# Router scoring and top-two expert selection: expert-major logits transposed back, and pairwise ranking within each group

A Trainium2 kernel in raw Bass, reviewed for correctness before it was run.

## The reference

~~~python
import jax, jax.numpy as jnp
from jax import lax
import numpy as np
D_MODEL = 1024
BATCH = 1
SEQ = 512
DEPTH = 2
LRU_WIDTH = 512
LRU_BLOCKS = 8
LRU_BLOCK = LRU_WIDTH // LRU_BLOCKS
CONV_WIDTH = 4
LRU_C = 8.0
MLA_HEADS = 4
QK_NOPE = 128
QK_ROPE = 64
QK_HEAD = QK_NOPE + QK_ROPE
V_HEAD = 128
Q_LORA = 768
KV_LORA = 256
MLA_WIDTH = MLA_HEADS * V_HEAD
MIX_WIDTH = LRU_WIDTH + MLA_WIDTH
IN_WIDTH = 2 * LRU_WIDTH + Q_LORA + KV_LORA + QK_ROPE
ROPE_BASE = 10000.0
Q_BLOCK = 128
N_EXPERTS = 16
N_GROUPS = 4
EXPERTS_PER_GROUP = N_EXPERTS // N_GROUPS
TOP_K = 2
D_EXPERT = 512
MOE_BLOCK = 128
DN_ALPHA = (2 * DEPTH) ** 0.25
DN_BETA = (8 * DEPTH) ** -0.25
EPS = 1e-6
kernel_name = 'hybrid_rglru_mla_moe_deepnorm'
def layer_norm(x, g, b):
    xf = x.astype(jnp.float32)
    mu = jnp.mean(xf, axis=-1, keepdims=True)
    var = jnp.mean(jnp.square(xf - mu), axis=-1, keepdims=True)
    return ((xf - mu) * lax.rsqrt(var + EPS) * g.astype(jnp.float32) + b.astype(jnp.float32)).astype(x.dtype)
def rms_norm(x, g):
    xf = x.astype(jnp.float32)
    ms = jnp.mean(xf * xf, axis=-1, keepdims=True)
    return (xf * lax.rsqrt(ms + EPS) * g.astype(jnp.float32)).astype(x.dtype)
def rope(x, pos):
    half = QK_ROPE // 2
    inv = ROPE_BASE ** (-jnp.arange(half, dtype=jnp.float32) / half)
    ang = pos.astype(jnp.float32)[:, None] * inv[None, :]
    cos = jnp.cos(ang)[None, :, None, :]
    sin = jnp.sin(ang)[None, :, None, :]
    xf = x.astype(jnp.float32)
    x1, x2 = xf[..., :half], xf[..., half:]
    return jnp.concatenate([x1 * cos - x2 * sin, x1 * sin + x2 * cos], axis=-1).astype(x.dtype)
def rg_lru_group(u, gate_in, conv_w, conv_b, w_rgate, b_rgate, w_igate, b_igate, lru_lambda):
    bsz, seq, _ = u.shape
    xc = lax.conv_general_dilated(u, conv_w[:, None, :], window_strides=(1,),
                                  padding=[(CONV_WIDTH - 1, 0)],
                                  dimension_numbers=('NWC', 'WIO', 'NWC'),
                                  feature_group_count=LRU_WIDTH) + conv_b
    xb = xc.reshape(bsz, seq, LRU_BLOCKS, LRU_BLOCK)
    r = jax.nn.sigmoid(jnp.einsum('bsnc,ncd->bsnd', xb, w_rgate) + b_rgate).reshape(bsz, seq, LRU_WIDTH)
    i = jax.nn.sigmoid(jnp.einsum('bsnc,ncd->bsnd', xb, w_igate) + b_igate).reshape(bsz, seq, LRU_WIDTH)
    log_a = (-LRU_C * r.astype(jnp.float32)) * jax.nn.softplus(-lru_lambda.astype(jnp.float32))
    a = jnp.exp(log_a)
    drive = jnp.sqrt(-jnp.expm1(2.0 * log_a)) * (i * xc).astype(jnp.float32)
    def combine(left, right):
        a1, b1 = left
        a2, b2 = right
        return a1 * a2, a2 * b1 + b2
    _, h = lax.associative_scan(combine, (a, drive), axis=1)
    return h.astype(u.dtype) * jax.nn.gelu(gate_in)
def causal_block_attention(q, k, v):
    bsz, seq, nh, dk = q.shape
    nb = seq // Q_BLOCK
    qb = q.reshape(bsz, nb, Q_BLOCK, nh, dk).transpose(1, 0, 2, 3, 4)
    k_pos = jnp.arange(seq)
    def one_block(args):
        qi, bi = args
        s = jnp.einsum('bqhd,bkhd->bhqk', qi, k, preferred_element_type=jnp.float32)
        q_pos = bi * Q_BLOCK + jnp.arange(Q_BLOCK)
        s = jnp.where(k_pos[None, :] <= q_pos[:, None], s, -jnp.inf)
        p = jax.nn.softmax(s, axis=-1)
        return jnp.einsum('bhqk,bkhd->bqhd', p.astype(v.dtype), v)
    out = lax.map(one_block, (qb, jnp.arange(nb)))
    return out.transpose(1, 0, 2, 3, 4).reshape(bsz, seq, nh * V_HEAD)
def mla_group(q_lat, kv_lat, k_rope_raw, q_norm_g, w_q_up, kv_norm_g, w_kv_up, pos):
    bsz, seq, _ = q_lat.shape
    q = jnp.einsum('bsr,rhd->bshd', rms_norm(q_lat, q_norm_g), w_q_up)
    q = jnp.concatenate([q[..., :QK_NOPE], rope(q[..., QK_NOPE:], pos)], axis=-1)
    kv = jnp.einsum('bsr,rhd->bshd', rms_norm(kv_lat, kv_norm_g), w_kv_up)
    k_nope, v = kv[..., :QK_NOPE], kv[..., QK_NOPE:]
    k_pe = rope(k_rope_raw[:, :, None, :], pos)
    k = jnp.concatenate([k_nope, jnp.broadcast_to(k_pe, (bsz, seq, MLA_HEADS, QK_ROPE))], axis=-1)
    return causal_block_attention(q * (QK_HEAD ** -0.5), k, v)
def route(x2, router_w, router_bias):
    n_tok = x2.shape[0]
    s = jax.nn.sigmoid(jnp.einsum('nd,de->ne', x2, router_w, preferred_element_type=jnp.float32))
    s_sel = (s + router_bias.astype(jnp.float32)).reshape(n_tok, N_GROUPS, EXPERTS_PER_GROUP)
    grp_score = jnp.sum(lax.top_k(s_sel, 2)[0], axis=-1)
    best_g = jnp.argmax(grp_score, axis=-1)
    _, local = lax.top_k(s_sel[jnp.arange(n_tok), best_g], TOP_K)
    expert_idx = best_g[:, None] * EXPERTS_PER_GROUP + local
    w = jnp.take_along_axis(s, expert_idx, axis=1)
    return expert_idx, w / jnp.sum(w, axis=-1, keepdims=True)
def moe_ffn(x2, router_w, router_bias, w_exp_gate, w_exp_up, w_exp_down):
    n_tok, d = x2.shape
    n_asg = n_tok * TOP_K
    expert_idx, gates = route(x2, router_w, router_bias)
    flat_e = expert_idx.reshape(-1)
    order = jnp.argsort(flat_e)
    sorted_e = flat_e[order]
    tok = order // TOP_K
    counts = jnp.bincount(flat_e, length=N_EXPERTS)
    padded = (counts + MOE_BLOCK - 1) // MOE_BLOCK * MOE_BLOCK
    pad_end = jnp.cumsum(padded)
    pad_start = pad_end - padded
    start = jnp.cumsum(counts) - counts
    dest = pad_start[sorted_e] + (jnp.arange(n_asg) - start[sorted_e])
    n_blocks = -(-n_asg // MOE_BLOCK) + N_EXPERTS
    buf = jnp.zeros((n_blocks * MOE_BLOCK, d), x2.dtype).at[dest].set(x2[tok])
    block_expert = jnp.minimum(jnp.searchsorted(pad_end, jnp.arange(n_blocks) * MOE_BLOCK, side='right'),
                               N_EXPERTS - 1)
    def expert_block(args):
        xb, e = args
        hb = jax.nn.silu(xb @ w_exp_gate[e]) * (xb @ w_exp_up[e])
        return hb @ w_exp_down[e]
    yb = lax.map(expert_block, (buf.reshape(n_blocks, MOE_BLOCK, d), block_expert))
    y_sorted = yb.reshape(n_blocks * MOE_BLOCK, d)[dest]
    g_sorted = gates.reshape(-1)[order].astype(x2.dtype)
    return jax.ops.segment_sum(y_sorted * g_sorted[:, None], tok, num_segments=n_tok)
def hybrid_layer(x, w_in, conv_w, conv_b, w_rgate, b_rgate, w_igate, b_igate, lru_lambda,
                 q_norm_g, w_q_up, kv_norm_g, w_kv_up, out_norm_g, w_out, ln1_g, ln1_b,
                 router_w, router_bias, w_exp_gate, w_exp_up, w_exp_down, ln2_g, ln2_b):
    bsz, seq, d = x.shape
    pos = jnp.arange(seq)
    z = jnp.einsum('bsd,dc->bsc', x, w_in)
    o1 = LRU_WIDTH
    o2 = 2 * LRU_WIDTH
    o3 = o2 + Q_LORA
    o4 = o3 + KV_LORA
    u, gate_in, q_lat, kv_lat, k_rope_raw = jnp.split(z, [o1, o2, o3, o4], axis=-1)
    lru_out = rg_lru_group(u, gate_in, conv_w, conv_b, w_rgate, b_rgate, w_igate, b_igate, lru_lambda)
    mla_out = mla_group(q_lat, kv_lat, k_rope_raw, q_norm_g, w_q_up, kv_norm_g, w_kv_up, pos)
    mix = jnp.concatenate([rms_norm(lru_out, out_norm_g[:LRU_WIDTH]),
                           rms_norm(mla_out, out_norm_g[LRU_WIDTH:])], axis=-1)
    h = jnp.einsum('bsc,cd->bsd', mix, w_out)
    x = layer_norm(DN_ALPHA * x + h, ln1_g, ln1_b)
    f = moe_ffn(x.reshape(bsz * seq, d), router_w, router_bias, w_exp_gate, w_exp_up, w_exp_down)
    return layer_norm(DN_ALPHA * x + f.reshape(bsz, seq, d), ln2_g, ln2_b)
def setup_inputs(seed: int = 0) -> dict:
    key = jax.random.key(seed)
    ks = jax.random.split(key, 24)
    L, D = DEPTH, D_MODEL
    nrm = lambda k, shape, scale: jax.random.normal(k, shape, jnp.float32) * scale
    x = jax.random.normal(ks[0], (BATCH, SEQ, D), jnp.float32)
    w_in = nrm(ks[1], (L, D, IN_WIDTH), D ** -0.5)
    conv_w = nrm(ks[2], (L, CONV_WIDTH, LRU_WIDTH), CONV_WIDTH ** -0.5)
    conv_b = nrm(ks[3], (L, LRU_WIDTH), 0.02)
    w_rgate = nrm(ks[4], (L, LRU_BLOCKS, LRU_BLOCK, LRU_BLOCK), LRU_BLOCK ** -0.5)
    b_rgate = nrm(ks[5], (L, LRU_BLOCKS, LRU_BLOCK), 0.02)
    w_igate = nrm(ks[6], (L, LRU_BLOCKS, LRU_BLOCK, LRU_BLOCK), LRU_BLOCK ** -0.5)
    b_igate = nrm(ks[7], (L, LRU_BLOCKS, LRU_BLOCK), 0.02)
    a0 = jax.random.uniform(ks[8], (L, LRU_WIDTH), jnp.float32, 0.9, 0.999)
    lru_lambda = jnp.log(a0) - jnp.log1p(-a0)
    q_norm_g = 1.0 + nrm(ks[9], (L, Q_LORA), 0.02)
    w_q_up = nrm(ks[10], (L, Q_LORA, MLA_HEADS, QK_HEAD), Q_LORA ** -0.5)
    kv_norm_g = 1.0 + nrm(ks[11], (L, KV_LORA), 0.02)
    kv_scale = jnp.concatenate([jnp.ones((QK_NOPE,), jnp.float32), jnp.full((V_HEAD,), DN_BETA, jnp.float32)])
    w_kv_up = nrm(ks[12], (L, KV_LORA, MLA_HEADS, QK_NOPE + V_HEAD), KV_LORA ** -0.5) * kv_scale
    out_norm_g = 1.0 + nrm(ks[13], (L, MIX_WIDTH), 0.02)
    w_out = nrm(ks[14], (L, MIX_WIDTH, D), MIX_WIDTH ** -0.5 * DN_BETA)
    ln1_g = 1.0 + nrm(ks[15], (L, D), 0.02)
    ln1_b = nrm(ks[16], (L, D), 0.02)
    router_w = nrm(ks[17], (D, N_EXPERTS), D ** -0.5)
    router_bias = nrm(ks[18], (N_EXPERTS,), 0.01)
    w_exp_gate = nrm(ks[19], (L, N_EXPERTS, D, D_EXPERT), D ** -0.5)
    w_exp_up = nrm(ks[20], (L, N_EXPERTS, D, D_EXPERT), D ** -0.5)
    w_exp_down = nrm(ks[21], (L, N_EXPERTS, D_EXPERT, D), D_EXPERT ** -0.5 * DN_BETA)
    ln2_g = 1.0 + nrm(ks[22], (L, D), 0.02)
    ln2_b = nrm(ks[23], (L, D), 0.02)
    return {'x': x, 'w_in': w_in, 'conv_w': conv_w, 'conv_b': conv_b,
            'w_rgate': w_rgate, 'b_rgate': b_rgate, 'w_igate': w_igate, 'b_igate': b_igate,
            'lru_lambda': lru_lambda, 'q_norm_g': q_norm_g, 'w_q_up': w_q_up,
            'kv_norm_g': kv_norm_g, 'w_kv_up': w_kv_up, 'out_norm_g': out_norm_g, 'w_out': w_out,
            'ln1_g': ln1_g, 'ln1_b': ln1_b, 'router_w': router_w, 'router_bias': router_bias,
            'w_exp_gate': w_exp_gate, 'w_exp_up': w_exp_up, 'w_exp_down': w_exp_down,
            'ln2_g': ln2_g, 'ln2_b': ln2_b}
def reference(x, w_in, conv_w, conv_b, w_rgate, b_rgate, w_igate, b_igate, lru_lambda,
              q_norm_g, w_q_up, kv_norm_g, w_kv_up, out_norm_g, w_out, ln1_g, ln1_b,
              router_w, router_bias, w_exp_gate, w_exp_up, w_exp_down, ln2_g, ln2_b):
    for l in range(DEPTH):
        x = hybrid_layer(x, w_in[l], conv_w[l], conv_b[l], w_rgate[l], b_rgate[l], w_igate[l], b_igate[l],
                         lru_lambda[l], q_norm_g[l], w_q_up[l], kv_norm_g[l], w_kv_up[l], out_norm_g[l],
                         w_out[l], ln1_g[l], ln1_b[l], router_w, router_bias,
                         w_exp_gate[l], w_exp_up[l], w_exp_down[l], ln2_g[l], ln2_b[l])
    return x
_drawn_inputs = setup_inputs
def setup_inputs(seed=0):
    import zlib
    import numpy as np
    out = dict(_drawn_inputs(seed))
    spreads = {}
    factors = {'b_rgate': 8.0, 'b_igate': 7.842, 'q_norm_g': 3.954, 'out_norm_g': 2.841}
    for name, (base, spread) in spreads.items():
        noise = np.random.default_rng([zlib.crc32(name.encode()), seed]).standard_normal(out[name].shape)
        drawn = base * np.exp(spread * noise) if base else spread * noise
        out[name] = __import__('jax').numpy.asarray(drawn.astype(out[name].dtype))
    for name, factor in factors.items():
        out[name] = (out[name] * factor).astype(out[name].dtype)
    return out
~~~

## The kernel before

This version passed the check below.

Parts that the change does not touch are left out, as marked.

~~~python
from contextlib import ExitStack
import concourse.bass as bass
from concourse import mybir
F32 = mybir.dt.float32
F32R = mybir.dt.float32r
I32 = mybir.dt.int32
ALU = mybir.AluOpType
ACT = mybir.ActivationFunctionType
AX = mybir.AxisListType
P = 128
D = 1024
SEQ = 512
DEPTH = 2
LRU = 512
HEADS = 4
ROPE = 64
QK_HEAD = 192
Q_LORA = 768
KV_LORA = 256
N_EXP = 16
N_GRP = 4
F_EXP = 512
EPS = 1e-6
ALPHA = float((2 * DEPTH) ** 0.25)
BIG = 1e30
KB = 1024
TT = SEQ // P
DT = D // P
LT = LRU // P
QT = Q_LORA // P
KT = KV_LORA // P
FT = F_EXP // P
HALF = D // 2
CH = 1024
RA = 4
RING = 12
PAIRS = RING // 2
MAX_BLOCKS = N_EXP - 1 + SEQ * 2 // P
N_IN = QT + KT + 1 + 2 * LT
C_K = N_IN
C_V = C_K + 1
C_Q = C_V + 1
C_OUT = C_Q + 2 * HEADS
N_CHUNK = C_OUT + 8
OUT_ORDER = ((0, 0), (0, 1), (1, 0), (1, 1), (0, 2), (0, 3), (1, 2), (1, 3))
M_K = N_IN
M_V = M_K + HEADS
M_Q = M_V + TT
MIX_STEP = 7
VALUE_STEPS = (7, 9, 13)
RECUR_STEPS = (0, 1, 4, 5)
def chunk_width(n):
    return Q_LORA if C_Q <= n < C_OUT else CH
SQ_GROUPS = (QT, KT, LT, HEADS)
def sq_taken(kappa):
    added = 0
    for n in SQ_GROUPS:
        if kappa < n:
            return added + max(kappa, 1)
        kappa -= n
        added += n - 1
ACT_HI = (0, 1, 2, 4, 5, 6, 8, 9, 10)
POOL_LO = (1, 3, 4, 6, 7)
IDENT, ONES, TRI, DUP, ROT = 0, 128, 256, 384, 512
CMASK = ROT + SEQ
EW = CMASK + P
GW = EW + TT * N_EXP
N_CST = GW + TT * N_GRP
CONV_W, CONV_B, B_R, B_I, LAM = 0, 4 * LT, 5 * LT, 6 * LT, 7 * LT
QG = 8 * LT
OG = QG + QT + KT
N_PAR = OG + DT
def build(nc, a, out):
    with ExitStack() as ctx:
        base = (nc.sbuf_base + 63) // 64 * 64
        def at(kb, name, shape, dt=F32):
            return nc.alloc_sbuf_tensor_at(name, shape, dt, offset=base + int(kb * KB))
        def sem(name):
            return ctx.enter_context(nc.semaphore(name))
        x = at(0, "x", [P, TT, D])
# ... lines 81 to 113 left out
        rt = at(199, "rt", [P, LT, SEQ])
        xg = at(179, "xg", [P, D])
        xb_hi = at(183, "xb_hi", [P, DT, P], F32R)
        xb_lo = at(187, "xb_lo", [P, DT, P], F32R)
        choose = at(191, "choose", [P, TT, P])
        ht_hi = at(191, "ht_hi", [P, FT, P], F32R)
        ht_lo = at(193, "ht_lo", [P, FT, P], F32R)
        sg = at(195, "sg", [P, F_EXP])
        hb = at(197, "hb", [P, F_EXP])
        yb = at(199, "yb", [P, D])
        N_BLK = MAX_BLOCKS + 2
        by_exp = at(199, "by_exp", [P, 2, N_BLK, N_EXP])
        yg = at(82, "yg", [P, 2 * TT, D])
        def hi(j):
            return hi_a[:, j, :] if j < RA else hi_b[:, j - RA, :]
        def lo(j):
            return lo_a[:, j, :] if j < RA else lo_b[:, j - RA, :]
        def raw(j):
            return raw_a[:, j, :] if j < RA else raw_b[:, j - RA, :]
        def f(ap):
            return ap.bitcast(F32)
        def root(t):
            return root_a[:, t, :] if t < 2 else root_b[:, t - 2, :]
        ident = cst[:, IDENT:IDENT + P]
        ones = cst[:, ONES:ONES + P]
# ... lines 139 to 142 left out
        bank = [ctx.enter_context(nc.psum_tensor(f"bank{i}", [P, 512], F32)) for i in range(8)]
        col = [0]
        def cols(n):
            s = small[:, col[0]:col[0] + n]
            col[0] += n
            return s
        eps = cols(1)
        sp_a, sp_b, sp_c, sp_d, sp_e = (cols(LT) for _ in range(5))
        c4, c8 = cols(LT), cols(LT)
        nmax, psum_, pinv = cols(16), cols(16), cols(16)
        stats = [cols(12) for _ in range(TT)]
        mv = [cols(2) for _ in range(TT)]
        std, rstd_t, nmr = cols(TT), cols(TT), cols(TT)
        s_e, sel, masked, pen, oh1, oh2, tmp, use = (cols(TT * N_EXP) for _ in range(8))
        g_a, g_b, g_c, g_d, g_e, g_f = (cols(TT * N_GRP) for _ in range(6))
        t_a, w1, w2, wr = (cols(TT) for _ in range(4))
        gate = cols(2 * TT)
        cnt, nb, cum = (cols(N_EXP) for _ in range(3))
        tot, first, tmp2, dst = sel, pen, masked, use
        iota = cols(P)
        idx = cols(2 * TT).bitcast(I32)
        nblk = cols(N_EXP).bitcast(I32)
        blk0, filled_rows = sel[:, 0:N_BLK], masked[:, 0:N_BLK]
        brows = cols(N_BLK).bitcast(I32)
        dstk = cols(2 * TT)
        assert col[0] < 1024
        xbuf = nc.dram_tensor("xbuf", (MAX_BLOCKS + 2, P, D), F32).ap()
        xrows = xbuf.rearrange("b p d -> (b p) d")
        init, filled = sem("init"), sem("filled")
        scat = sem("scat")
        scat_goal, gath_goal = nc.scalar.alloc_register("scat_goal"), nc.vector.alloc_register("gath_goal")
        pre_in = [sem(f"pre_in{i}") for i in range(RA)]
        pre_goal = nc.scalar.alloc_register("pre_goal")
        names = """par_in gates_in ln1_in ln2_in xt_t xt_h xt_l gemm ev_dve ev_act a_hi a_lo
            sqd sqa sums_q sums_kv rs_std nrm_h nrm_l kdup krd xcd gmm gact ixd tanhd geld sqrtd lrud decd
            sc nm ex pn ptr pte pv mla opd vd stdd lnx lng lnb lnp x1d x1e lg sgd used_d pfx nbd
            chain_d mixs_l mixs_m nz lnm lnm_p chosen rowsd c4d xal
            xg_in xbt hbt sgs hbd xbh xbh2 xbl htt hth htl yev1 yevd yst allst
            sp_abs sp_exp pad""".split()
        S = {n: sem(n) for n in names}
        raw_in = [sem(f"raw_in{i}") for i in range(RA)]
        pair_in = [sem(f"pair_in{i}") for i in range(PAIRS)]
        w_hi = [sem(f"w_hi{j}") for j in range(RING)]
        w_lo = [sem(f"w_lo{j}") for j in range(RING)]
        w_used = [sem(f"w_used{j}") for j in range(RING)]
        gath = [sem(f"gath{i}") for i in range(TT)]
        every = list(S.values()) + raw_in + pair_in + w_hi + w_lo + w_used
        def chunk_freed(n):
            if n < C_K:
# ... lines 192 to 209 left out
        with nc.Block() as block:
            @block.sync
            def _(sp):
                sp.dma_start(x[:, :, :], a["x"][0].rearrange("(i p) d -> p i d", p=P)).then_inc(init, 16)
                sp.dma_start(cst[:, :], a["cst"][:, 0:N_CST]).then_inc(init, 16)
                sp.dma_start(iota, a["cst"][:, N_CST:N_CST + P]).then_inc(init, 16)
                sp.dma_start(rw[:, :], a["rw"][:, :]).then_inc(init, 16)
                sp.dma_start(rb[:, :], a["rb"][:, :]).then_inc(init, 16)
                for n in range(RA):
                    sp.dma_start(raw(n), a["wm"][0, n]).then_inc(pre_in[n], 16)
# ... lines 220 to 228 left out
        with nc.Fori(0, DEPTH) as ly:
            with nc.Block() as block:
                @block.sync
                def _(sp):
                    sp.dma_start(par[:, :], a["par"][bass.ds(ly, 1)].rearrange("l p n -> (l p) n")).then_inc(S["par_in"], 16)
                    sp.dma_start(gatew[:, :, :], a["gw"][bass.ds(ly, 1)].rearrange("l p (t n) -> (l p) t n", n=P)).then_inc(S["gates_in"], 16)
                    for n in range(RA, N_CHUNK):
# ... lines 236 to 238 left out
                        if n < RA + (MAX_BLOCKS + 3) // 2:
                            with sp.If(ly < 1):
                                for b in range(2 * (n - RA), min(2 * (n - RA) + 2, MAX_BLOCKS + 2)):
                                    sp.dma_start(xbuf[b], cst[:, 0:D]).then_inc(filled, 16)
                    sp.wait_ge(S["lrud"], LT)
                    sp.dma_start(lnbc[:, :, :], a["ln"][bass.ds(ly, 1), 0].rearrange("l c d -> (l c) d").partition_broadcast(P)).then_inc(S["ln1_in"], 16)
# ... lines 245 to 250 left out
                    def land(e, pairs):
                        for t in pairs:
                            dst = raw_a[:, 2 * t:2 * t + 2, :] if 2 * t < RA else raw_b[:, 2 * t - RA:2 * t - RA + 2, :]
                            sp.dma_start(dst, a["we"][bass.ds(ly, 1), bass.ds(e, 1), t].rearrange("l e p n -> (l e p) n").rearrange("p (c n) -> p c n", c=2)).then_inc(pair_in[t], 16)
                    one, two = sp.alloc_register("sp_one"), sp.alloc_register("sp_two")
                    sp.reg_mov(one, 1)
# ... lines 257 to 286 left out
                def _(pe):
# ... lines 288 to 358 left out
                    def score(s):
# ... lines 360 to 372 left out
                        nc.tensor.matmul(o[:, 0:w], q[:, HEADS + h, i * P:w], kr[:, 0:w], start=False, stop=False)
                        nc.tensor.matmul(o[:, i * P:w], ident, cmask, start=False, stop=True).then_inc(S["sc"], 1)
                    def values(h):
                        pe.wait_ge(S["pte"], TT * (h + 1))
# ... lines 377 to 397 left out
                    STEPS = HEADS * TT
                    score(0)
                    for s in range(STEPS):
# ... lines 401 to 407 left out
                        if s == MIX_STEP:
                            pe.wait_ge(S["sqa"], QT + KT - 2 + LT - 1)
                            nc.tensor.matmul(bank[7][:, :], ones, acc[:, 0, :], start=True, stop=True).then_inc(S["mixs_l"], 1)
                        if s >= STEPS - 5:
                            early(s - STEPS + 5)
# ... lines 413 to 422 left out
                    pe.wait_ge(S["sqa"], QT + KT - 2 + 2 * (LT - 1))
                    nc.tensor.matmul(bank[6][:, :], ones, acc[:, 1, :], start=True, stop=True).then_inc(S["mixs_m"], 1)
                    project(0, (0, 1), 3).then_inc(S["opd"], 1)
                    pe.wait_ge(S["ex"], STEPS)
# ... lines 427 to 434 left out
                        project(1, (2, 3), i).then_inc(S["opd"], 1)
                    def turn(i):
                        pe.wait_ge(*normed(i))
                        for c in range(DT):
                            m = nc.tensor.transpose(bank[i + c // 4 * 4][:, c % 4 * P:(c % 4 + 1) * P], x[:, i, c * P:(c + 1) * P], ident)
                        m.then_inc(S["x1d"], 1)
                    turn(0)
                    for i in range(TT):
                        if i + 1 < TT:
                            turn(i + 1)
                        pe.wait_ge(S["x1e"], i + 1)
                        for k in range(DT):
                            m = nc.tensor.matmul(bank[i][:, 0:N_EXP], x1t[:, k, i * P:(i + 1) * P], rw[:, k * N_EXP:(k + 1) * N_EXP], start=(k == 0), stop=(k == DT - 1))
                        m.then_inc(S["lg"], 1)
                    pe.wait_ge(S["used_d"], 1)
                    nc.tensor.matmul(bank[4][:, 0:TT * N_EXP], tri, use, start=True, stop=True)
                    nc.tensor.matmul(bank[7][:, 0:TT * N_EXP], ones, use, start=True, stop=True).then_inc(S["pfx"], 1)
                    def turn_x(half, s):
                        for c in range(4 * half, 4 * half + 4):
                            m = nc.tensor.transpose(bank[2 + half][:, c % 4 * P:(c % 4 + 1) * P], xg[:, c * P:(c + 1) * P], ident)
                        m.then_inc(s, 1)
                    g, gm, g16, lap, lapd = (pe.alloc_register(n) for n in ("pe_g", "pe_gm", "pe_g16", "pe_lap", "pe_lapd"))
                    pe.reg_mov(g, 1)
                    pe.reg_mov(gm, 0)
                    pe.reg_mov(g16, 16)
                    pe.reg_mov(lap, 2)
                    pe.reg_mov(lapd, 2)
                    def down():
                        pe.wait_ge(S["yevd"], gm)
                        pe.wait_ge(S["htl"], gm)
                        for j in range(8, RING):
                            pe.wait_ge(w_lo[j], lapd)
                            for half in range(2):
                                m = mm3(bank[5 + half][:, :], ht_hi[:, j - 8, :], ht_lo[:, j - 8, :], hi(j)[:, half * HALF:(half + 1) * HALF], lo(j)[:, half * HALF:(half + 1) * HALF], j == 8, j == RING - 1)
                            m.then_inc(w_used[j], 1)
                    pe.wait_ge(S["chosen"], 1)
                    pe.wait_ge(S["sgd"], TT)
                    for c in range(DT):
                        for i in range(TT):
                            m = nc.tensor.matmul(bank[2 + c // 4][:, c % 4 * P:(c % 4 + 1) * P], x[:, i, c * P:(c + 1) * P], choose[:, i, :], start=(i == 0), stop=(i == TT - 1))
                        if c % 4 == 3:
                            m.then_inc((S["xbt"], S["hbt"])[c // 4], 1)
                    with pe.Fori(0, N_EXP) as e:
                        blocks = pe.value_load(nblk[0:1, bass.ds(e, 1)], min_val=1, max_val=TT)
                        with pe.Fori(0, blocks):
                            pe.wait_ge(S["xbl"], g)
                            for side in range(2):
                                for j in range(4 * side, 4 * side + 4):
                                    pe.wait_ge(w_lo[j], lap)
# ... lines 484 to 503 left out
                def _(act):
                    def split(n):
# ... lines 506 to 511 left out
                        nc.scalar.activation(hi(n % RA)[:, 0:w], raw(n % RA)[:, 0:w], ACT.Copy).then_inc(S["a_hi"], 1)
                    def upper(tile, src):
                        nrm[0] += 1
                        act.wait_ge(S["nz"], nrm[0])
                        nc.scalar.activation(n_hi[:, tile, :], src, ACT.Copy).then_inc(S["nrm_h"], 1)
                    def square(kappa, src):
                        if kappa >= 2:
# ... lines 519 to 532 left out
                    for n in range(N_IN):
# ... lines 534 to 546 left out
                        if QT + KT + 4 <= n < QT + KT + 4 + QT // 2:
                            for k in range(2):
                                tile = 2 * (n - QT - KT - 4) + k
                                upper(tile, z_lat[:, tile, :])
                    def leave(m, dst, scale=1.0):
                        act.wait_ge(S["gemm"], m + 1)
                        nc.scalar.activation(dst, bank[m % 2][:, :], ACT.Copy, scale=scale).then_inc(S["ev_act"], 1)
                    def gates(t):
                        act.wait_ge(S["gmm"], 2 * t + 1)
                        nc.scalar.activation(rt[:, t, :], bank[4][:, :], ACT.Sigmoid, bias=par[:, B_R + t:B_R + t + 1]).then_inc(S["gact"], 1)
                        act.wait_ge(S["gmm"], 2 * t + 2)
                        nc.scalar.activation(z_u[:, t, 3:3 + SEQ], bank[5][:, :], ACT.Sigmoid, bias=par[:, B_I + t:B_I + t + 1]).then_inc(S["gact"], 1)
                        if t == 0:
                            act.wait_ge(S["c4d"], 1)
                            act.wait_ge(S["nrm_l"], QT + KT)
                        act.wait_ge(S["gact"], 2 * t + 2)
# ... lines 563 to 594 left out
                    STEPS = HEADS * TT
                    for s in range(STEPS):
# ... lines 597 to 618 left out
                        if s == MIX_STEP:
                            act.wait_ge(S["mixs_l"], 1)
                            deviation(bank[7], LRU)
                        if s in (MIX_STEP + 2, MIX_STEP + 3):
# ... lines 623 to 629 left out
                    for h in range(HEADS - 2, HEADS):
                        act.wait_ge(S["mla"], h + 1)
                        square(QT + KT + LT + h, q[:, h, :])
                    act.wait_ge(S["mixs_m"], 1)
                    deviation(bank[6], HEADS * P)
                    split(C_OUT + 4)
# ... lines 636 to 640 left out
                    def norm(k):
                        for i in range(TT):
# ... lines 643 to 647 left out
                            nc.scalar.activation(x[:, i, :], x[:, i, :], ACT.Identity, bias=nmr[:, i:i + 1], scale=rstd_t[:, i:i + 1]).then_inc(S["lng"], 1)
                    def upper_0(js):
                        act.wait_ge(S["opd"], 2 + TT)
                        for j in js:
                            act.wait_ge(pair_in[j // 2], 16)
                            nc.scalar.activation(hi(j), raw(j), ACT.Copy).then_inc(w_hi[j], 1)
                    def transposed_out(i):
                        act.wait_ge(S["x1d"], i + 1)
                        s = slice(i * P, (i + 1) * P)
                        nc.scalar.activation(x1t[:, 0:4, s], bank[i][:, :].rearrange("p (k c) -> p k c", c=P), ACT.Copy)
                        nc.scalar.activation(x1t[:, 4:8, s], bank[4 + i][:, :].rearrange("p (k c) -> p k c", c=P), ACT.Copy).then_inc(S["x1e"], 1)
                    norm(0)
                    for i in range(1, TT):
                        upper_0(range(2 * i - 2, 2 * i))
                        transposed_out(i)
                    upper_0(range(2 * TT - 2, 2 * TT))
                    for i in range(TT):
                        act.wait_ge(S["lg"], i + 1)
                        nc.scalar.activation(s_e[:, i * N_EXP:(i + 1) * N_EXP], bank[i][:, 0:N_EXP], ACT.Sigmoid).then_inc(S["sgd"], 1)
                    upper_0(range(2 * TT, RING))
                    g, gp, gm, gm16, g16, l1x, l2x = (act.alloc_register(n) for n in ("a_g", "a_gp", "a_gm", "a_gm16", "a_g16", "a_l1x", "a_l2x"))
                    xrow, yrow = act.alloc_register("a_xrow"), act.alloc_register("a_yrow")
                    act.reg_mov(gm, 0)
                    act.reg_mov(g, 1)
                    act.reg_mov(gp, 2)
                    act.reg_mov(gm16, 0)
                    act.reg_mov(g16, 16)
                    act.reg_mov(l1x, 16)
                    act.reg_mov(l2x, 32)
                    act.reg_mov(xrow, 2)
                    act.reg_mov(yrow, 0)
                    def upper_w(js, used, landed):
# ... lines 680 to 684 left out
                    def upper_x(count):
# ... lines 686 to 688 left out
                        nc.scalar.activation(xb_hi[:, 4:8, :], bank[3][:, :].rearrange("p (k c) -> p k c", c=P), ACT.Copy).then_inc(S["xbh2"], 1)
                    def travel(rows, dma):
                        with act.If(rows > P // 2):
                            with act.If(rows > 3 * P // 4):
# ... lines 693 to 704 left out
                    def outputs():
                        act.wait_ge(w_used[RING - 1], g)
                        act.wait_ge(S["yst"], gm16)
                        nc.scalar.activation(yb[:, 0:HALF], bank[5][:, :], ACT.Copy)
# ... lines 709 to 715 left out
                    act.reg_add(scat_goal, scat_goal, 16 * 2 * TT)
                    act.wait_ge(S["rowsd"], 1)
                    with act.Fori(0, N_EXP) as e:
                        blocks = act.value_load(nblk[0:1, bass.ds(e, 1)], min_val=1, max_val=TT)
# ... lines 720 to 747 left out
                def _(dve):
                    done = [0]
                    def link(ins):
                        done[0] += 1
                        ins.then_inc(S["chain_d"], 1)
                        dve.wait_ge(S["chain_d"], done[0])
                    def split(n):
                        w = chunk_width(n)
                        dve.wait_ge(S["a_hi"], n + 1)
                        nc.vector.tensor_tensor(lo(n % RA)[:, 0:w], raw(n % RA)[:, 0:w], f(hi(n % RA)[:, 0:w]), ALU.subtract).then_inc(S["a_lo"], 1)
                    nrm = [0]
                    def lower(tile, src):
                        nrm[0] += 1
                        dve.wait_ge(S["nrm_h"], nrm[0])
# ... lines 762 to 868 left out
                    def divide(s):
                        dve.wait_ge(S["ex"], s + 1)
                        link(nc.vector.reciprocal(pinv[:, s:s + 1], psum_[:, s:s + 1]))
                        w = (s % TT + 1) * P
                        nc.vector.tensor_scalar(prob[:, s % 2, 0:w], prob[:, s % 2, 0:w], pinv[:, s:s + 1], None, ALU.mult).then_inc(S["pn"], 1)
                    def head_out(h):
                        dve.wait_ge(S["pv"], h + 1)
                        nc.vector.tensor_copy(q[:, h, :], bank[6][:, :]).then_inc(S["mla"], 1)
                    STEPS = HEADS * TT
                    for s in range(STEPS):
                        w = (s % TT + 1) * P
                        dve.wait_ge(S["sc"], s + 1)
                        nc.vector.tensor_reduce(nmax[:, s:s + 1], bank[4 + s % 2][:, 0:w], AX.X, ALU.max, negate=True).then_inc(S["nm"], 1)
                        if s:
                            divide(s - 1)
# ... lines 884 to 923 left out
                    def gain(k, i):
                        dve.wait_ge(S["lng"], TT * k + i + 1)
                        nc.vector.tensor_tensor(x[:, i, :], x[:, i, :], lnbc[:, 0, :], ALU.mult).then_inc(S["lnm"], 1)
                    def shift(k, i):
                        dve.wait_ge(S["lnm"], TT * k + i + 1)
                        nc.vector.tensor_tensor(x[:, i, :], x[:, i, :], lnbc[:, 1, :], ALU.add).then_inc(S["lnb"], 1)
                    for i in range(TT + 1):
# ... lines 931 to 942 left out
                        if i < TT:
                            invert(0, i)
                        if i == TT:
                            shift(0, i - 1)
                    for j in range(RA):
                        dve.wait_ge(w_hi[j], 1)
                        nc.vector.tensor_tensor(lo(j), raw(j), f(hi(j)), ALU.subtract).then_inc(w_lo[j], 1)
                    def rows(ap, n):
                        return ap.rearrange("p (i n) -> p i n", n=n)
                    def wide(ap, n):
                        return ap.unsqueeze(2).to_broadcast([P, ap.shape[1], n])
                    tt = nc.vector.tensor_tensor
                    dve.wait_ge(S["sgd"], TT)
                    link(tt(sel, s_e, rb[:, :], ALU.add))
                    quad = rows(sel, 4)
                    tt(g_a, quad[:, :, 0], quad[:, :, 1], ALU.max)
                    tt(g_b, quad[:, :, 0], quad[:, :, 1], ALU.min)
                    tt(g_c, quad[:, :, 2], quad[:, :, 3], ALU.max)
                    link(tt(g_d, quad[:, :, 2], quad[:, :, 3], ALU.min))
                    tt(g_e, g_a, g_c, ALU.max)
                    tt(g_f, g_a, g_c, ALU.min)
                    link(tt(g_b, g_b, g_d, ALU.max))
                    link(tt(g_f, g_f, g_b, ALU.max))
                    link(tt(g_e, g_e, g_f, ALU.add))
                    def first_best(values_, n, weights, out_):
                        link(nc.vector.tensor_reduce(t_a, rows(values_, n), AX.X, ALU.max))
                        link(tt(rows(out_, n), rows(values_, n), wide(t_a, n), ALU.is_equal))
                        link(tt(out_, out_, weights, ALU.mult))
                        link(nc.vector.tensor_reduce(t_a, rows(out_, n), AX.X, ALU.max))
                        link(tt(rows(out_, n), rows(out_, n), wide(t_a, n), ALU.is_equal))
                    first_best(g_e, N_GRP, cst[:, GW:GW + TT * N_GRP], g_a)
                    link(nc.vector.tensor_scalar(g_b, g_a, BIG, -BIG, ALU.mult, ALU.add))
                    link(tt(rows(masked, 4), quad, wide(g_a, 4), ALU.mult))
                    link(tt(rows(masked, 4), rows(masked, 4), wide(g_b, 4), ALU.add))
                    ew = cst[:, EW:EW + TT * N_EXP]
                    first_best(masked, N_EXP, ew, oh1)
                    link(nc.vector.scalar_tensor_tensor(out=masked, in0=oh1, scalar=-BIG, in1=masked, op0=ALU.mult, op1=ALU.add))
                    first_best(masked, N_EXP, ew, oh2)
                    tt(use, oh1, oh2, ALU.add).then_inc(S["used_d"], 1)
                    dve.wait_ge(S["pfx"], 1)
                    link(nc.vector.tensor_copy(tot, bank[7][:, 0:TT * N_EXP]))
                    link(nc.vector.tensor_reduce(cnt, tot.rearrange("p (i n) -> p n i", n=N_EXP), AX.X, ALU.add))
                    link(nc.vector.tensor_scalar(nb, cnt, float(P), 1.0, ALU.is_gt, ALU.add))
                    for k in range(2, TT):
                        link(nc.vector.scalar_tensor_tensor(out=nb, in0=cnt, scalar=float(k * P), in1=nb, op0=ALU.is_gt, op1=ALU.add))
                    link(nc.vector.tensor_tensor_scan(cum, ones[:, 0:N_EXP], nb, 0.0, ALU.mult, ALU.add))
                    link(tt(cum, cum, nb, ALU.subtract))
                    link(nc.vector.tensor_scalar(first[:, 0:N_EXP], cum, float(P), None, ALU.mult))
                    for i in range(1, TT):
                        link(tt(first[:, i * N_EXP:(i + 1) * N_EXP], first[:, (i - 1) * N_EXP:i * N_EXP], tot[:, (i - 1) * N_EXP:i * N_EXP], ALU.add))
                    link(tt(dst, bank[4][:, 0:TT * N_EXP], first, ALU.add))
                    tt(tmp, dst, oh1, ALU.mult)
                    link(tt(tmp2, dst, oh2, ALU.mult))
                    nc.vector.tensor_reduce(dstk[:, 0:TT], rows(tmp, N_EXP), AX.X, ALU.add)
                    link(nc.vector.tensor_reduce(dstk[:, TT:2 * TT], rows(tmp2, N_EXP), AX.X, ALU.add))
                    nc.vector.tensor_copy(nblk, nb)
                    nc.vector.tensor_copy(idx, dstk).then_inc(S["nbd"], 1)
                    dve.wait_ge(S["nbd"], 1)
                    for i in range(TT):
                        link(nc.vector.tensor_scalar(choose[:, i, :], iota, dstk[:, i:i + 1], None, ALU.is_equal))
                        m = nc.vector.scalar_tensor_tensor(out=choose[:, i, :], in0=iota, scalar=dstk[:, TT + i:TT + i + 1], in1=choose[:, i, :], op0=ALU.is_equal, op1=ALU.add)
                    m.then_inc(S["chosen"], 1)
                    link(nc.vector.tensor_scalar(blk0, iota[:, 0:N_BLK], float(P), None, ALU.mult))
                    link(tt(cnt, cnt, first[:, 0:N_EXP], ALU.add))
# ... lines 1007 to 1014 left out
                    link(nc.vector.tensor_reduce(filled_rows, mine, AX.X, ALU.add))
                    nc.vector.tensor_copy(brows, filled_rows).then_inc(S["rowsd"], 1)
                    link(tt(tmp, s_e, oh1, ALU.mult))
                    link(nc.vector.tensor_reduce(w1, rows(tmp, N_EXP), AX.X, ALU.add))
# ... lines 1019 to 1031 left out
                    def split_w(js, used, landed, lap):
                        for j in js:
# ... lines 1034 to 1037 left out
                            if j not in POOL_LO:
                                dve.wait_ge(w_hi[j], lap)
                                nc.vector.tensor_tensor(lo(j), raw(j), f(hi(j)), ALU.subtract).then_inc(w_lo[j], 1)
                    def lower_x(count):
                        dve.wait_ge(S["xbh"], count)
                        nc.vector.tensor_tensor(xb_lo[:, 0:4, :], bank[2][:, :].rearrange("p (k c) -> p k c", c=P), f(xb_hi[:, 0:4, :]), ALU.subtract)
                        dve.wait_ge(S["xbh2"], count)
                        nc.vector.tensor_tensor(xb_lo[:, 4:8, :], bank[3][:, :].rearrange("p (k c) -> p k c", c=P), f(xb_hi[:, 4:8, :]), ALU.subtract).then_inc(S["xbl"], 1)
                    lower_x(1)
                    dve.wait_ge(S["xg_in"], 16)
                    for i in range(TT):
                        nc.vector.tensor_scalar(x[:, i, :], x[:, i, :], ALPHA, None, ALU.mult).then_inc(S["xal"], 1)
                    with dve.Fori(0, N_EXP) as e:
                        blocks = dve.value_load(nblk[0:1, bass.ds(e, 1)], min_val=1, max_val=TT)
                        with dve.Fori(0, blocks) as b:
# ... lines 1053 to 1065 left out
                            dve.wait_ge(S["hth"], g)
                            nc.vector.tensor_tensor(ht_lo[:, :, :], bank[4][:, :].rearrange("p (k c) -> p k c", c=P), f(ht_hi[:, :, :]), ALU.subtract).then_inc(S["htl"], 1)
                            with dve.If(b < 1):
                                with dve.If(e > 0):
# ... lines 1070 to 1072 left out
                        for r, by in ((l1, 1), (l2, 1), (l1x, 16), (l2x, 16)):
                            dve.reg_add(r, r, by)
                    dve.wait_ge(S["xal"], TT)
                    for i in range(TT):
                            dve.wait_ge(gath[i], gath_goal)
# ... lines 1078 to 1082 left out
                    gain(1, TT - 1)
                    dve.wait_ge(S["lnm"], TT + 1)
                    nc.vector.tensor_tensor(x[:, TT - 1, :], x[:, TT - 1, :], lnbc[:, 1, :], ALU.add).then_inc(S["lnb"], 1)
                    dve.reg_add(gath_goal, gath_goal, 32)
                @block.gpsimd
                def _(pool):
# ... lines 1089 to 1108 left out
                    def moved(k):
                        for i in range(TT - 1):
                            if k:
                                if i == 0:
                                    pool.wait_ge(S["ln2_in"], 16)
                                pool.wait_ge(S["lng"], TT + i + 1)
                                nc.gpsimd.tensor_tensor(x[:, i, :], x[:, i, :], lnbc[:, 0, :], ALU.mult).then_inc(S["lnm_p"], 1)
                                pool.wait_ge(S["lnm_p"], i + 1)
                            else:
                                pool.wait_ge(S["lnm"], i + 1)
                            nc.gpsimd.tensor_tensor(x[:, i, :], x[:, i, :], lnbc[:, 1, :], ALU.add).then_inc(S["lnp"], 1)
                    moved(0)
                    for j in range(RA, RING):
                        pool.wait_ge(w_hi[j], 1)
                        nc.gpsimd.tensor_tensor(lo(j), raw(j), f(hi(j)), ALU.subtract).then_inc(w_lo[j], 1)
                    pool.wait_ge(S["nbd"], 1)
                    pool.wait_ge(filled, 16 * (MAX_BLOCKS + 2))
                    pool.wait_ge(S["lnb"], 1)
                    for k in range(2):
                        for i in range(TT):
                            c = k * TT + i
                            pool.indirect_dma_start(out=xrows, out_offset=bass.IndirectOffsetOnAxis(ap=idx[:, c:c + 1], axis=0), in_=x[:, i, :], in_offset=None).then_inc(scat, 16)
                    lap = pool.alloc_register("p_lap")
                    pool.reg_mov(lap, 2)
                    with pool.Fori(1, N_EXP):
                        for j in POOL_LO:
                            pool.wait_ge(w_hi[j], lap)
                            nc.gpsimd.tensor_tensor(lo(j), raw(j), f(hi(j)), ALU.subtract).then_inc(w_lo[j], 1)
                        pool.reg_add(lap, lap, 1)
                    pool.wait_ge(S["allst"], 1)
                    for i in range(TT):
                        for k in range(2):
                            c = k * TT + i
                            pool.indirect_dma_start(out=yg[:, 2 * i + k, :], out_offset=None, in_=xrows, in_offset=bass.IndirectOffsetOnAxis(ap=idx[:, c:c + 1], axis=0)).then_inc(gath[i], 16)
                    moved(1)
            with nc.Block() as block:
# ... lines 1145 to 1169 left out
ARRAYS = ("x", "cst", "rw", "rb", "par", "gw", "ln", "wm", "we")
def kernel(x, w_in, conv_w, conv_b, w_rgate, b_rgate, w_igate, b_igate, lru_lambda, q_norm_g, w_q_up, kv_norm_g, w_kv_up,
           out_norm_g, w_out, ln1_g, ln1_b, router_w, router_bias, w_exp_gate, w_exp_up, w_exp_down, ln2_g, ln2_b):
    import numpy as np
    import concourse.bacc as bacc
    from concourse.bass_utils import run_bass_kernel_spmd
    pos = np.arange(SEQ, dtype=np.float32)
    inv = (np.float32(10000.0) ** (-np.arange(ROPE // 2, dtype=np.float32) / np.float32(ROPE // 2))).astype(np.float32)
    ang = pos[None, :] * inv[:, None]
    cos, sin = np.cos(ang), np.sin(ang)
    r = np.arange(P)
    pieces = [np.eye(P), np.ones((P, P)), r[:, None] < r[None, :],
              r[:, None] % ROPE == r[None, :] % ROPE, np.concatenate([cos, cos, -sin, sin]), np.where(r[None, :] <= r[:, None], 0.0, -BIG),
              np.tile(np.arange(N_EXP, 0, -1), (P, TT)), np.tile(np.arange(N_GRP, 0, -1), (P, TT)), np.tile(r, (P, 1))]
    cst = np.concatenate([np.asarray(p, np.float32) for p in pieces], axis=1)
    def tiles(w):
        w = np.asarray(w)
        return np.moveaxis(w.reshape(w.shape[0], w.shape[1] // P, P, *w.shape[2:]), 2, 1)
    def columns(v):
        v = np.asarray(v).reshape(DEPTH, -1)
        return np.moveaxis(v.reshape(DEPTH, -1, P), 2, 1)
    par = np.concatenate([columns(np.asarray(conv_w)), columns(conv_b), columns(b_rgate), columns(b_igate), columns(lru_lambda),
                          columns(q_norm_g), columns(kv_norm_g), columns(out_norm_g)], axis=2)
    gw = np.zeros((DEPTH, P, 2 * LT, P), np.float32)
    for s, w in enumerate((w_rgate, w_igate)):
        w = np.asarray(w).reshape(DEPTH, LT, 2, 64, 64)
# ... lines 1196 to 1226 left out
    for name in ARRAYS:
        arrays[name + "_in"] = np.ascontiguousarray(host[name])
        args[name] = nc.dram_tensor(name + "_in", arrays[name + "_in"].shape, F32, kind="ExternalInput").ap()
    out = nc.dram_tensor("out_dram", (1, SEQ, D), F32, kind="ExternalOutput").ap()
# ... lines 1231 to 1233 left out
~~~

## The change

The router's logits are computed with the small router weights as the stationary operand, giving experts on partitions and tokens along the free dimension. Each sigmoid can then start as soon as its token tile is ready, and PE transposes return the scores to token-major form. The long chain of min, max and masking steps on VectorE is replaced by a rank of each expert inside its group of four, from which the group score, the best group and both one-hot choices follow. The aim is a shorter serial stretch between the first layer norm and the dispatch of tokens.

~~~diff
--- before.py
+++ after.py
@@ -64,9 +64,10 @@
 IDENT, ONES, TRI, DUP, ROT = 0, 128, 256, 384, 512
 CMASK = ROT + SEQ
 EW = CMASK + P
 GW = EW + TT * N_EXP
-N_CST = GW + TT * N_GRP
+EARLIER = GW + TT * N_GRP
+N_CST = EARLIER + 16
 CONV_W, CONV_B, B_R, B_I, LAM = 0, 4 * LT, 5 * LT, 6 * LT, 7 * LT
 QG = 8 * LT
 OG = QG + QT + KT
 N_PAR = OG + DT
@@ -122,8 +123,10 @@
         hb = at(197, "hb", [P, F_EXP])
         yb = at(199, "yb", [P, D])
         N_BLK = MAX_BLOCKS + 2
         by_exp = at(199, "by_exp", [P, 2, N_BLK, N_EXP])
+        pairs4 = at(199, "pairs4", [P, 2, 4 * TT * N_EXP])
+        scores_t = at(201, "scores_t", [N_EXP, TT, P])
         yg = at(82, "yg", [P, 2 * TT, D])
         def hi(j):
             return hi_a[:, j, :] if j < RA else hi_b[:, j - RA, :]
         def lo(j):
@@ -152,14 +155,14 @@
         nmax, psum_, pinv = cols(16), cols(16), cols(16)
         stats = [cols(12) for _ in range(TT)]
         mv = [cols(2) for _ in range(TT)]
         std, rstd_t, nmr = cols(TT), cols(TT), cols(TT)
-        s_e, sel, masked, pen, oh1, oh2, tmp, use = (cols(TT * N_EXP) for _ in range(8))
-        g_a, g_b, g_c, g_d, g_e, g_f = (cols(TT * N_GRP) for _ in range(6))
+        s_e, sel, masked, rank, oh1, oh2, tmp, use = (cols(TT * N_EXP) for _ in range(8))
+        g_a, g_e = (cols(TT * N_GRP) for _ in range(2))
         t_a, w1, w2, wr = (cols(TT) for _ in range(4))
         gate = cols(2 * TT)
         cnt, nb, cum = (cols(N_EXP) for _ in range(3))
-        tot, first, tmp2, dst = sel, pen, masked, use
+        tot, first, tmp2, dst = sel, rank, masked, use
         iota = cols(P)
         idx = cols(2 * TT).bitcast(I32)
         nblk = cols(N_EXP).bitcast(I32)
         blk0, filled_rows = sel[:, 0:N_BLK], masked[:, 0:N_BLK]
@@ -175,9 +178,9 @@
         pre_goal = nc.scalar.alloc_register("pre_goal")
         names = """par_in gates_in ln1_in ln2_in xt_t xt_h xt_l gemm ev_dve ev_act a_hi a_lo
             sqd sqa sums_q sums_kv rs_std nrm_h nrm_l kdup krd xcd gmm gact ixd tanhd geld sqrtd lrud decd
             sc nm ex pn ptr pte pv mla opd vd stdd lnx lng lnb lnp x1d x1e lg sgd used_d pfx nbd
-            chain_d mixs_l mixs_m nz lnm lnm_p chosen rowsd c4d xal
+            chain_d mixs_l mixs_m nz lnm lnm_p chosen scd rowsd c4d xal
             xg_in xbt hbt sgs hbd xbh xbh2 xbl htt hth htl yev1 yevd yst allst
             sp_abs sp_exp pad""".split()
         S = {n: sem(n) for n in names}
         raw_in = [sem(f"raw_in{i}") for i in range(RA)]
@@ -443,12 +446,16 @@
                         if i + 1 < TT:
                             turn(i + 1)
                         pe.wait_ge(S["x1e"], i + 1)
                         for k in range(DT):
-                            m = nc.tensor.matmul(bank[i][:, 0:N_EXP], x1t[:, k, i * P:(i + 1) * P], rw[:, k * N_EXP:(k + 1) * N_EXP], start=(k == 0), stop=(k == DT - 1))
+                            m = nc.tensor.matmul(bank[i][0:N_EXP, 0:P], rw[:, k * N_EXP:(k + 1) * N_EXP], x1t[:, k, i * P:(i + 1) * P], start=(k == 0), stop=(k == DT - 1))
                         m.then_inc(S["lg"], 1)
+                    for i in range(TT):
+                        pe.wait_ge(S["sgd"], i + 1)
+                        m = nc.tensor.transpose(bank[4][:, i * N_EXP:(i + 1) * N_EXP], scores_t[:, i, :], ident[0:N_EXP, 0:N_EXP])
+                    m.then_inc(S["scd"], 1)
                     pe.wait_ge(S["used_d"], 1)
-                    nc.tensor.matmul(bank[4][:, 0:TT * N_EXP], tri, use, start=True, stop=True)
+                    nc.tensor.matmul(bank[5][:, 0:TT * N_EXP], tri, use, start=True, stop=True)
                     nc.tensor.matmul(bank[7][:, 0:TT * N_EXP], ones, use, start=True, stop=True).then_inc(S["pfx"], 1)
                     def turn_x(half, s):
                         for c in range(4 * half, 4 * half + 4):
                             m = nc.tensor.transpose(bank[2 + half][:, c % 4 * P:(c % 4 + 1) * P], xg[:, c * P:(c + 1) * P], ident)
@@ -467,9 +474,8 @@
                             for half in range(2):
                                 m = mm3(bank[5 + half][:, :], ht_hi[:, j - 8, :], ht_lo[:, j - 8, :], hi(j)[:, half * HALF:(half + 1) * HALF], lo(j)[:, half * HALF:(half + 1) * HALF], j == 8, j == RING - 1)
                             m.then_inc(w_used[j], 1)
                     pe.wait_ge(S["chosen"], 1)
-                    pe.wait_ge(S["sgd"], TT)
                     for c in range(DT):
                         for i in range(TT):
                             m = nc.tensor.matmul(bank[2 + c // 4][:, c % 4 * P:(c % 4 + 1) * P], x[:, i, c * P:(c + 1) * P], choose[:, i, :], start=(i == 0), stop=(i == TT - 1))
                         if c % 4 == 3:
@@ -656,16 +662,19 @@
                         s = slice(i * P, (i + 1) * P)
                         nc.scalar.activation(x1t[:, 0:4, s], bank[i][:, :].rearrange("p (k c) -> p k c", c=P), ACT.Copy)
                         nc.scalar.activation(x1t[:, 4:8, s], bank[4 + i][:, :].rearrange("p (k c) -> p k c", c=P), ACT.Copy).then_inc(S["x1e"], 1)
                     norm(0)
+                    def sigmoid(i):
+                        act.wait_ge(S["lg"], i + 1)
+                        nc.scalar.activation(scores_t[:, i, :], bank[i][0:N_EXP, 0:P], ACT.Sigmoid).then_inc(S["sgd"], 1)
                     for i in range(1, TT):
                         upper_0(range(2 * i - 2, 2 * i))
                         transposed_out(i)
-                    upper_0(range(2 * TT - 2, 2 * TT))
-                    for i in range(TT):
-                        act.wait_ge(S["lg"], i + 1)
-                        nc.scalar.activation(s_e[:, i * N_EXP:(i + 1) * N_EXP], bank[i][:, 0:N_EXP], ACT.Sigmoid).then_inc(S["sgd"], 1)
-                    upper_0(range(2 * TT, RING))
+                        if i > 1:
+                            sigmoid(i - 2)
+                    sigmoid(TT - 2)
+                    sigmoid(TT - 1)
+                    upper_0(range(2 * TT - 2, RING))
                     g, gp, gm, gm16, g16, l1x, l2x = (act.alloc_register(n) for n in ("a_g", "a_gp", "a_gm", "a_gm16", "a_g16", "a_l1x", "a_l2x"))
                     xrow, yrow = act.alloc_register("a_xrow"), act.alloc_register("a_yrow")
                     act.reg_mov(gm, 0)
                     act.reg_mov(g, 1)
@@ -951,35 +960,38 @@
                         return ap.rearrange("p (i n) -> p i n", n=n)
                     def wide(ap, n):
                         return ap.unsqueeze(2).to_broadcast([P, ap.shape[1], n])
                     tt = nc.vector.tensor_tensor
-                    dve.wait_ge(S["sgd"], TT)
-                    link(tt(sel, s_e, rb[:, :], ALU.add))
-                    quad = rows(sel, 4)
-                    tt(g_a, quad[:, :, 0], quad[:, :, 1], ALU.max)
-                    tt(g_b, quad[:, :, 0], quad[:, :, 1], ALU.min)
-                    tt(g_c, quad[:, :, 2], quad[:, :, 3], ALU.max)
-                    link(tt(g_d, quad[:, :, 2], quad[:, :, 3], ALU.min))
-                    tt(g_e, g_a, g_c, ALU.max)
-                    tt(g_f, g_a, g_c, ALU.min)
-                    link(tt(g_b, g_b, g_d, ALU.max))
-                    link(tt(g_f, g_f, g_b, ALU.max))
-                    link(tt(g_e, g_e, g_f, ALU.add))
+                    dve.wait_ge(S["scd"], 1)
+                    nc.vector.tensor_copy(s_e, bank[4][:, 0:TT * N_EXP])
+                    link(tt(sel, bank[4][:, 0:TT * N_EXP], rb[:, :], ALU.add))
+                    QUADS = TT * N_GRP
+                    other = rows(sel, 4).unsqueeze(2).to_broadcast([P, QUADS, 4, 4])
+                    own = rows(sel, 4).unsqueeze(3).to_broadcast([P, QUADS, 4, 4])
+                    earlier = cst[:, EARLIER:EARLIER + 16].rearrange("p (e j) -> p e j", j=4).unsqueeze(1).to_broadcast([P, QUADS, 4, 4])
+                    larger, equal = (pairs4[:, k].rearrange("p (q e j) -> p q e j", e=4, j=4) for k in range(2))
+                    tt(larger, other, own, ALU.is_gt)
+                    link(tt(equal, other, own, ALU.is_equal))
+                    link(tt(equal, equal, earlier, ALU.mult))
+                    link(tt(pairs4[:, 0], pairs4[:, 0], pairs4[:, 1], ALU.add))
+                    link(nc.vector.tensor_reduce(rank, rows(pairs4[:, 0], 4), AX.X, ALU.add))
+                    link(nc.vector.tensor_scalar(tmp, rank, 1.5, None, ALU.is_gt))
+                    link(nc.vector.tensor_scalar(use, tmp, -1.0, 1.0, ALU.mult, ALU.add))
+                    link(tt(tmp, sel, use, ALU.mult))
+                    link(nc.vector.tensor_reduce(g_e, rows(tmp, 4), AX.X, ALU.add))
                     def first_best(values_, n, weights, out_):
                         link(nc.vector.tensor_reduce(t_a, rows(values_, n), AX.X, ALU.max))
                         link(tt(rows(out_, n), rows(values_, n), wide(t_a, n), ALU.is_equal))
                         link(tt(out_, out_, weights, ALU.mult))
                         link(nc.vector.tensor_reduce(t_a, rows(out_, n), AX.X, ALU.max))
                         link(tt(rows(out_, n), rows(out_, n), wide(t_a, n), ALU.is_equal))
                     first_best(g_e, N_GRP, cst[:, GW:GW + TT * N_GRP], g_a)
-                    link(nc.vector.tensor_scalar(g_b, g_a, BIG, -BIG, ALU.mult, ALU.add))
-                    link(tt(rows(masked, 4), quad, wide(g_a, 4), ALU.mult))
-                    link(tt(rows(masked, 4), rows(masked, 4), wide(g_b, 4), ALU.add))
-                    ew = cst[:, EW:EW + TT * N_EXP]
-                    first_best(masked, N_EXP, ew, oh1)
-                    link(nc.vector.scalar_tensor_tensor(out=masked, in0=oh1, scalar=-BIG, in1=masked, op0=ALU.mult, op1=ALU.add))
-                    first_best(masked, N_EXP, ew, oh2)
-                    tt(use, oh1, oh2, ALU.add).then_inc(S["used_d"], 1)
+                    tt(rows(use, 4), rows(use, 4), wide(g_a, 4), ALU.mult).then_inc(S["used_d"], 1)
+                    link(nc.vector.tensor_scalar(oh1, rank, 0.5, None, ALU.is_gt))
+                    link(nc.vector.tensor_scalar(oh1, oh1, -1.0, 1.0, ALU.mult, ALU.add))
+                    dve.wait_ge(S["used_d"], 1)
+                    link(tt(oh1, oh1, use, ALU.mult))
+                    link(tt(oh2, use, oh1, ALU.subtract))
                     dve.wait_ge(S["pfx"], 1)
                     link(nc.vector.tensor_copy(tot, bank[7][:, 0:TT * N_EXP]))
                     link(nc.vector.tensor_reduce(cnt, tot.rearrange("p (i n) -> p n i", n=N_EXP), AX.X, ALU.add))
                     link(nc.vector.tensor_scalar(nb, cnt, float(P), 1.0, ALU.is_gt, ALU.add))
@@ -989,9 +1001,9 @@
                     link(tt(cum, cum, nb, ALU.subtract))
                     link(nc.vector.tensor_scalar(first[:, 0:N_EXP], cum, float(P), None, ALU.mult))
                     for i in range(1, TT):
                         link(tt(first[:, i * N_EXP:(i + 1) * N_EXP], first[:, (i - 1) * N_EXP:i * N_EXP], tot[:, (i - 1) * N_EXP:i * N_EXP], ALU.add))
-                    link(tt(dst, bank[4][:, 0:TT * N_EXP], first, ALU.add))
+                    link(tt(dst, bank[5][:, 0:TT * N_EXP], first, ALU.add))
                     tt(tmp, dst, oh1, ALU.mult)
                     link(tt(tmp2, dst, oh2, ALU.mult))
                     nc.vector.tensor_reduce(dstk[:, 0:TT], rows(tmp, N_EXP), AX.X, ALU.add)
                     link(nc.vector.tensor_reduce(dstk[:, TT:2 * TT], rows(tmp2, N_EXP), AX.X, ALU.add))
@@ -1179,9 +1191,10 @@
     cos, sin = np.cos(ang), np.sin(ang)
     r = np.arange(P)
     pieces = [np.eye(P), np.ones((P, P)), r[:, None] < r[None, :],
               r[:, None] % ROPE == r[None, :] % ROPE, np.concatenate([cos, cos, -sin, sin]), np.where(r[None, :] <= r[:, None], 0.0, -BIG),
-              np.tile(np.arange(N_EXP, 0, -1), (P, TT)), np.tile(np.arange(N_GRP, 0, -1), (P, TT)), np.tile(r, (P, 1))]
+              np.tile(np.arange(N_EXP, 0, -1), (P, TT)), np.tile(np.arange(N_GRP, 0, -1), (P, TT)),
+              np.tile((np.arange(4)[None, :] < np.arange(4)[:, None]).reshape(-1), (P, 1)), np.tile(r, (P, 1))]
     cst = np.concatenate([np.asarray(p, np.float32) for p in pieces], axis=1)
     def tiles(w):
         w = np.asarray(w)
         return np.moveaxis(w.reshape(w.shape[0], w.shape[1] // P, P, *w.shape[2:]), 2, 1)
~~~

## The check

The check is the build for the chip, then a run in the instruction-level simulator with its race detector on. The run must end, and the outputs must be finite and agree with the reference within bounds. The ways it can end:

A. it passes
B. a data race: two accesses to the same memory (SBUF, PSUM or DRAM) that nothing orders, a PSUM bank conflict among them
C. a semaphore race: a wait that different increments can meet, or an increment or clear that is not ordered with a wait and can change what the wait sees
D. deadlock or hang: instructions wait on each other for ever, whether the build finds the cycle, the simulator stops, or the run times out
E. NaN or inf turns up in an output or on the way
F. wrong values: finite, but they differ from the reference by more than the check allows
G. a read of memory that was never written or still holds another tile's data, or an access out of bounds
H. the build refuses the kernel: no space, an operand or instruction that the hardware rules do not allow, or a check of the builder such as low-precision accumulation
I. the chip stops the program with an error

## The review, before the run

**Logits and PSUM banks 0 to 3.** The matmul now writes `bank[i][0:N_EXP, 0:P]` with `rw[:, k*16:(k+1)*16]` stationary. K is 128, M is 16 and N is 128, so the shapes agree. It follows `pe.wait_ge(S["x1e"], i + 1)`, which covers the evacuation of that bank. `start` on k == 0 clears the first quadrant and the other seven steps accumulate there. The next writer of banks 2 and 3 is the `choose` gather. Its own `sgd` wait is gone, but PE has already waited `sgd` up to 4 in the transpose loop.

**Order of ACT against PE.** ACT runs `transposed_out(2)`, `sigmoid(0)`, `transposed_out(3)`, `sigmoid(1)`, `sigmoid(2)`, `sigmoid(3)`.
- `sigmoid(0)` needs `lg` 1, which needs `x1e` 1.
- `transposed_out(3)` needs `turn(3)`, which PE issues after the second logits. Those need only `x1e` 2.
- No cycle exists. VectorE's waits on `w_hi[0..3]` are met by the first two `upper_0` calls. `upper_0(6..11)` still runs and feeds the pool loop.

**Transposes.** `scores_t[:, i, :]` is [16, 128] and the identity is `ident[0:16, 0:16]`, so the output is [128, 16] in its own columns of bank 4. Several transposes packed into one bank is the pattern `turn` already uses. The Trainium skill's PSUM page says this is harmless because nothing accumulates. Bank 4's earlier reader is covered by `x1e`. VectorE reads it after `scd`, which the last transpose raises once.

**Banks 5 and 7.** The prefix product moves to bank 5, whose reader `transposed_out(1)` is covered. VectorE reads it in `dst`, before `chosen`. `down` writes bank 5 only after PE has waited on `chosen`. Each VectorE instruction has one PSUM input.

**SBUF overlays.** `pairs4` takes 2 KB at 199 and `scores_t` takes 2 KB at 201.
- Both lie under `rt` (199 to 207), `yb` and `by_exp` (3200 bytes).
- `rt` belongs to the recurrence, long before, with PE, ACT and VectorE waits in between.
- `by_exp` is written after `scd`, so the transposes have finished reading `scores_t`.
- `yb` is written after `rowsd`.
- `scores_t` is written while `x1t` is live, and the allocation of `x1t` is not shown. It is 16 KB; 179 to 195 would leave this place free. This overlay deserves the least trust.

**Constants.** `EARLIER` is 1232 and `N_CST` is 1248. The host list inserts 16 columns before `iota`, which matches. `cst` grows from 4928 to 4992 bytes. The slot is not shown, but a 5 KB slot would hold it.

**Ranking.**
- `other[q,e,j]` is sel[j], `own` is sel[e], and `earlier` is j < e in (e j) order.
- Rank counts larger values plus equal earlier ones, which is the tie order of `top_k`.
- `rank > 1.5` inverted gives the top two. Their sum with zeros is exactly a + b.
- `oh1` is rank 0 in the best group, and `oh2 = use - oh1` is rank 1.
- Access patterns have three free dimensions, within the 3-D patterns the Trainium skill's DVE operand page gives for tensor_tensor.

**Same-engine ordering.** Dependent steps go through `link`. `s_e` is written unlinked, but the next instruction is linked, as in older code. The in-place product on `use` raises `used_d`, and VectorE waits on it before reading `use`.

**Aliases.** `first` reuses `rank` after `oh1` is built. `dst` reuses `use` after `pfx`, when PE has read it. `tot` reuses `sel` after its last use.

**Semaphores.** `scd` is in `names`, so it joins `every` with the rest. `used_d` is raised once per layer.

**Numerics.** Swapping operands can change rounding in the logits by an ulp or so. A near-tie could flip an expert, but this is unlikely over 1024 token routings.

Chances: A 86%, B 4%, C 1%, D 2%, E 1%, F 3%, G 1%, H 2%, I 0%.

Forecast: A.

## The result

The version passed the check.

## Why

No run with a part left out is shown. The evidence is that the version before passed, this version passed, and the lines can be traced.

**ACT and PE waiting on each other.** In PE's code, `turn(i + 1)` comes before `pe.wait_ge(S["x1e"], i + 1)`, and the logits of tile i follow. In ACT's code, `sigmoid(i - 2)` comes after `transposed_out(i)`. So `sigmoid(0)` waits for `lg` 1, whose matmuls need only `x1e` 1. PE reaches `turn(3)` once it has passed `x1e` 2, so, as far as the printed lines show, `transposed_out(3)` does not wait on any `sigmoid`. Had `sigmoid(i)` stood before `transposed_out(i)`, ACT would wait for `lg` i + 1 while PE waited for an `x1e` increment later in ACT's own code, and both would hang (not run).

**The removed wait.** `pe.wait_ge(S["sgd"], TT)` kept the `choose` matmuls off banks 2 and 3 until ACT had read the logits there; `chosen` did so too, since VectorE passed its own `sgd` wait before raising it. The transpose loop, earlier on PE, now waits `sgd` up to i + 1 = 4. Without those waits the gather could overwrite logits still being read, and the transposes could read `scores_t` before it is written.

**Bank 4 and bank 5.** The four transposes write columns 0 to 63 of bank 4, and the last one raises `scd`. VectorE reads these scores only after `dve.wait_ge(S["scd"], 1)`. The prefix product goes to bank 5, and `dst` reads bank 5 after `pfx`. Changing only one of those two lines would have added scores, or other old data, to the row numbers. `scd` is listed in `names`, so it belongs to `every` like the older semaphores in that list.

**Reused SBUF.** `pairs4` occupies 199 to 201 KB and `scores_t` 201 to 203 KB. `by_exp` (3200 bytes) and `yb` overlap both. The writes of `by_exp` are in omitted lines, apparently VectorE's between `blk0` and `filled_rows`; there VectorE has passed `scd`, so PE has finished with `scores_t`. `first` takes over `rank` only after `oh1` is built from it. `dst` takes over `use` only after `pfx`, when PE has read `use`.

**Constants.** `EARLIER` is 1232 and `N_CST` is 1248. The host inserts its 16 columns before `np.tile(r, (P, 1))`, so `iota` still loads from the right place. Had they been appended after it, `iota` would have begun at 16 and `choose` would have selected wrong rows.

**Ranking.** For expert e the rank counts larger values plus equal ones with j < e. This gives distinct ranks 0 to 3 in the reference's tie order. `rank > 1.5` inverted keeps two experts, and their masked sum is the group score. With `>=` in place of `is_gt` in the line that writes `larger`, each expert would count itself and the thresholds would be off by one.

**Not settled.** The pass does not show which checks came close. The placement of `x1t`, the `cst` slot, the call of `transposed_out(0)` and the semaphore clearing are in omitted lines. The result is consistent with all of them being right. Whether any tie arose in the inputs is also not shown.

## On a chip

The Trainium skill's page "ScalarE: Activation LUTs" says that sigmoid is a spline fit with a generation budget of 40 ULP, so router scores on a chip may differ slightly, and a near-tie could select another expert. Nothing shown says how closely the simulator follows that table or how close the nearest tie is.

## The review in hindsight

The forecast was right. The deciding step was the trace of ACT's new order against PE's: `turn(3)` "which PE issues after the second logits. Those need only `x1e` 2". That closed the hang. Noticing that the removed `sgd` wait is subsumed by the transpose loop closed the reuse of banks 2 and 3.

Two statements were weaker than they read. For `rt`, "long before, with PE, ACT and VectorE waits in between" quotes no line. The remark that a 5 KB slot "would hold" `cst` assumes a slot size. Both depend partly on omitted lines, and the review did mark the `cst` slot and the placement of `x1t` as not shown. Its 4% for a race fits that uncertainty.

## What to carry to other kernels

When work on one engine is moved earlier among other work, write down the semaphore value each wait needs and check that neither its increment nor anything that increment itself waits for stands later in the waiting engine's own code. When a wait is deleted, list every buffer it protected and find the wait that now covers each one. When a result moves to another bank or a constant table gains columns, compare the producer's and the consumer's index, host list included. When a rank replaces a chain of max and mask steps, work out the tie order and the thresholds by hand.
